# A change to a kernel

A Trainium2 kernel in raw Bass. Each change is traced through the code before it is run; then its result is given, and at the end why.

## The inputs

From the reference program:

~~~python
D_MODEL = 1024
BATCH = 1
SEQ = 512
DEPTH = 1
N_MIXERS = 2
N_ATTN_LAYERS = (DEPTH + N_MIXERS - 1) // N_MIXERS
N_FOURIER_LAYERS = DEPTH // N_MIXERS
N_DIFF_HEADS = 8
DIFF_HEAD_DIM = D_MODEL // N_DIFF_HEADS // 2
DIFF_V_DIM = 2 * DIFF_HEAD_DIM
Q_BLOCK = 128
N_FOURIER_GROUPS = 4
FOURIER_GROUP_DIM = D_MODEL // N_FOURIER_GROUPS
N_EXPERT_GROUPS = 4
EXPERTS_PER_GROUP = 4
N_EXPERTS = N_EXPERT_GROUPS * EXPERTS_PER_GROUP
EXPERT_TOP_K = 2
D_EXPERT = D_MODEL // 2
N_ADA = 6
ADA_INIT_SCALE = 0.5
EPS = 1e-6
DEPTH_2 = 2
N_ATTN_HEADS = 8
HEAD_DIM = D_MODEL // 16
ATTN_DIM = N_ATTN_HEADS * HEAD_DIM
FORGET_BIAS_MEAN = 3.0
POOL_WINDOWS = (2, 4, 8, 16)
N_POOL_GROUPS = len(POOL_WINDOWS)
POOL_GROUP_DIM = D_MODEL // 8
POOL_DIM = N_POOL_GROUPS * POOL_GROUP_DIM
EVEN_IN_DIM = 3 * ATTN_DIM + N_ATTN_HEADS + POOL_DIM
EVEN_MIX_DIM = ATTN_DIM + POOL_DIM
CONV_DIM = D_MODEL
CONV_WIDTH = 31
D_FF = 2816
FFN_CONV_WIDTH = 3
N_EVEN = (DEPTH_2 + 1) // 2
def setup_inputs(seed=0):
    out = dict(first_inputs(seed))
    for name, value in second_inputs(seed + 1).items():
        if name != "x":
            out[name + "_2"] = value
    return out
def setup_inputs(seed=0):
    import zlib
    import numpy as np
    out = dict(_drawn_inputs(seed))
    spreads = {}
    factors = {'norm_mix': 5.969,
     'norm_ffn': 4.306,
     'attn_lam_q1': 200.0,
     'attn_lam_k1': 53.16,
     'attn_lam_q2': 8.0,
     'attn_lam_k2': 8.0,
     'attn_subln': 6.316,
     'router_group_b': 8.0,
     'router_expert_b': 8.0,
     'even_q_norm_g_2': 6.118,
     'even_k_norm_g_2': 4.964,
     'odd_dw_b_2': 3.254,
     'odd_ln_b_2': 6.627,
     'ffn_conv_b_2': 3.172}
    for name, (base, spread) in spreads.items():
        noise = np.random.default_rng([zlib.crc32(name.encode()), seed]).standard_normal(out[name].shape)
        drawn = base * np.exp(spread * noise) if base else spread * noise
        out[name] = __import__('jax').numpy.asarray(drawn.astype(out[name].dtype))
    for name, factor in factors.items():
        out[name] = (out[name] * factor).astype(out[name].dtype)
    return out
~~~

## The kernel

This version passes the check below. Parts that the changes do not touch are left out, as marked.

~~~python
from contextlib import ExitStack
import concourse.bass as bass
from concourse import mybir
F32 = mybir.dt.float32
F32R = mybir.dt.float32r
I32 = mybir.dt.int32
U32 = mybir.dt.uint32
ALU = mybir.AluOpType
ACT = mybir.ActivationFunctionType
AX = mybir.AxisListType
P = 128
T = 512
NT = T // P
D = 1024
KC = D // P
H = 8
DH = 64
NE = 16
NG = 4
# ... lines 20 to 22 left out
FC = FF // P
WIN = (2, 4, 8, 16)
TAPS = 31
SLOTS = 4
AHEAD = 2
RING = 12
# ... lines 29 to 32 left out
MEAN = 6
SUMMED = KC - 2
LATE = 2
COPIES = 2 * NE - LATE
# ... lines 37 to 42 left out
A_GROUPS = 32 // SLOTS
STREAM_B = 180
POOL_TAPS = 9
SHIFTS = 4
GROUPS = P // 32
PE_SETS = 3
# ... lines 49 to 54 stand in the diff
ON_FRESH = (3, 5, 7, 9)
CONV_I = 24
LAM_INIT = 0.2
Q2, K2, U2, OUT2 = 4, 5, 6, 16
GSTEPS = NT * H
SPREAD_AFTER = {15: 4, 16: 5, 18: 6, 19: 7}
# ... lines 61 to 73 left out
CONST = Cols([("eps", 1), ("eps2", 1), ("one", 1), ("pick", NT * P), ("ident", P), ("upto", P), ("before", P), ("dist", 2 * T - P), ("causal", P),
# ... lines 75 to 81 left out
class Stream:
    def __init__(self, sem, name, src, raw, hi, lo, loaded=None, before=0):
        self.src, self.raw, self.hi, self.lo = src, raw, hi, lo
        self.loaded = [sem(f"{name}_loaded{s}") for s in range(SLOTS)] if loaded is None else loaded
        self.before = before
        self.hi_done = sem(f"{name}_hi_done")
        self.lo_done = sem(f"{name}_lo_done")
        self.used = sem(f"{name}_used")
    def load(self, sp, i, c, src_i=None):
        s = c % SLOTS
        j = i if src_i is None else src_i
        src = self.src[j:j + 1, s] if isinstance(j, int) else self.src[bass.ds(j, 1), s]
        sp.wait_ge(self.lo_done, i * SLOTS + (c + 1))
        sp.dma_start(self.raw[:, s, :], src).then_inc(self.loaded[s], 16)
    def split_hi(self, act, i, c):
        s = c % SLOTS
        act.wait_ge(self.loaded[s], i * 16 + (self.before + 16 * (c // SLOTS + 1)))
        act.wait_ge(self.used, i * SLOTS + (c + 1))
        act.activation(self.hi[:, s, :], self.raw[:, s, :], ACT.Copy).then_inc(self.hi_done, 1)
    def split_lo(self, dve, i, c):
        s = c % SLOTS
        dve.wait_ge(self.hi_done, i * SLOTS + (c + 1))
        dve.tensor_tensor(self.lo[:, s, :], self.raw[:, s, :], self.hi[:, s, :].bitcast(F32),
                          ALU.subtract).then_inc(self.lo_done, 1)
    def ready(self, pe, i, c):
# ... lines 107 to 112 left out
class ExpertStream:
    def __init__(self, sem, src, ring, hi, lo, loaded):
        self.src, self.ring, self.hi, self.lo = src, ring, hi, lo
        self.loaded = loaded
        self.hi_done = sem("m_hi_done")
        self.lo_done = sem("m_lo_done")
        self.used = sem("m_used")
    def load(self, sp, base, i, c):
        sp.wait_ge(self.lo_done, base + (c + 1))
        src = self.src[i:i + 1, c] if isinstance(i, int) else self.src[bass.ds(i, 1), c]
        sp.dma_start(self.ring[:, c], src).then_inc(self.loaded[c][0], 16)
    def split_hi(self, act, base, lap, c):
        loaded, before = self.loaded[c % RING]
        act.wait_ge(loaded, lap * 16 + (before + 16 * (c // RING + 1)))
        act.wait_ge(self.used, base + (c + 1))
        act.activation(self.hi[c % PARTS_M], self.ring[:, c % RING], ACT.Copy).then_inc(self.hi_done, 1)
    def split_lo(self, dve, base, c):
        dve.wait_ge(self.hi_done, base + (c + 1))
        dve.tensor_tensor(self.lo[c % PARTS_M], self.ring[:, c % RING], self.hi[c % PARTS_M].bitcast(F32),
                          ALU.subtract).then_inc(self.lo_done, 1)
    def ready(self, pe, base, c):
# ... lines 134 to 138 left out
def build(nc, a, out):
    ctx = ExitStack()
    with ctx:
        def sb(name, shape, dt=F32, stack=ctx):
            return stack.enter_context(nc.sbuf_tensor(name, shape, dt))
        def sem(name):
# ... lines 145 to 155 left out
        with ExitStack() as st:
            tmp = sb("tmp", [P, 4, T], stack=st)
# ... lines 158 to 172 left out
        std, rstd = junk[:, 0], junk[:, 1]
# ... lines 174 to 205 left out
        with ExitStack() as st:
# ... lines 207 to 220 left out
            r_kept = const[:, CONST["before"].start:CONST["before"].start + T]
            sel = const[:, CONST["before"].start:CONST["dist"].stop].rearrange("p (h c) -> p h c", h=H)
# ... lines 223 to 229 left out
        with ExitStack() as st:
            with ExitStack() as st2:
                act_out = sb("act_out", [P, KC, T], stack=st2)
            blocks = act_out[:].rearrange("p k (n c) -> p (k n) c", c=32)
            c_lo = sb("c_lo", [P, KC, T], F32R, stack=st)
            c_hi = sb("c_hi", [P, KC, T], F32R, stack=st)
            conv = sb("conv", [P, KC, T], stack=st)
# ... lines 237 to 242 stand in the diff
        with ExitStack() as st:
            with ExitStack() as st2:
                sb("h_tok_at", [P, KC * T], stack=st2)
                h_tok = sb("h_tok", [P, NT, D], stack=st2)
            y_tok = sb("y_tok", [P, 2, NT, D], stack=st)
            e_x0 = sb("e_x0", [P, D], stack=st)
# ... lines 249 to 256 left out
            e_y0 = sb("e_y0", [P, D], stack=st)
            m_hi = sb("m_hi", [P, PARTS_M - SLOTS, 1024], F32R, stack=st)
            m_lo = sb("m_lo", [P, PARTS_M - SLOTS, 1024], F32R, stack=st)
            e_x = [e_x0, sb("e_x1", [P, D], stack=st)]
            e_y = [e_y0, sb("e_y1", [P, D], stack=st)]
# ... lines 262 to 277 left out
            std_of = tmp[:, 0].rearrange("p (t c) -> p t c", t=NT)
# ... lines 279 to 285 left out
        h_dram = nc.dram_tensor("h_dram", (T, D), F32, kind="Internal").ap()
        s_dram = nc.dram_tensor("s_dram", (1, D), F32, kind="Internal").ap()
        y_dram = nc.dram_tensor("y_dram", (2 * T + LATE, D), F32, kind="Internal").ap()
        c_dram = nc.dram_tensor("c_dram", (H, T), F32, kind="Internal").ap()
        ps = ctx.enter_context(nc.psum_tensor("ps", [P, 8, T], F32))
        SSQ, RB = 7, 6
        def o_bank(h):
            return SSQ if h < 5 or h == H - 1 else h - 5
        def s_bank(g):
            return 0 if g >= CARRY else g % 2 * 2
        def p_bank(m):
# ... lines 297 to 302 stand in the diff
            return g // 8, g % 2, g % 8 // 2
        def turned_at(t):
            return (0, 2, 4, 0)[t]
        R_AT = 2 * P
        LAM_AT = T - 2
        STEPS = NT * H
# ... lines 309 to 312 left out
        def C(name, i=0, w=None):
            s = CONST[name]
            return const[:, s] if w is None else const[:, s.start + i:s.start + i + w]
        def PR(name, i=0, w=None):
            s = PARAM[name]
            return param[:, s] if w is None else param[:, s.start + i:s.start + i + w]
# ... lines 319 to 322 left out
        sa = Stream(sem, "a", a["w_a"], raw, w_hi, w_lo)
        def sems(names):
            return [sem(n) for n in names.split()]
        in_const, in_x, in_x1, in_param, in_c = sems("in_const in_x in_x1 in_param in_c")
        in_ada = [sem(f"in_ada{f}") for f in range(KC)]
        in_late = [sem(f"in_late{s}") for s in range(SLOTS)]
        sb_ = Stream(sem, "b", a["w_b"], raw, w_hi, w_lo, in_late, 16 * KC)
        fetched = [sem(f"fetched{s}") for s in range(2)]
        sm = ExpertStream(sem, a["w_m"], ring, [w_hi[:, s] for s in range(SLOTS)] + [m_hi[:, s] for s in range(PARTS_M - SLOTS)],
# ... lines 332 to 336 left out
        late_done = sem("late_done")
        x_new, sq_done, sq_free = sems("x_new sq_done sq_free")
        std_done, rstd_done, rms_step, rb_done = sems("std_done rstd_done rms_step rb_done")
        t_done, hhi_done, hlo_done = sems("t_done hhi_done hlo_done")
# ... lines 341 to 357 left out
        out_sem = sem("out_sem")
# ... lines 359 to 361 left out
        wf_done = sem("wf_done")
        f_step, f_exp = sems("f_step f_exp")
        negc_done, glu_zero = ones_done, rb_copied
        sel_done = sem("sel_done")
        c_stored, c_spread = in_c, y_loaded
        win_step, mix_step, mixed_done, pool_mm = sems("win_step mix_step mixed_done pool_mm")
        g_ck, g_nck, g_s, g_free, g_nm, g_exp, g_r, g_p = sems(
            "g_ck g_nck g_s g_free g_nm g_exp g_r g_p")
        g_tr, g_pt, g_o, g_hi, g_lo = sems("g_tr g_pt g_o g_hi g_lo")
        tap0, tap1, conv_done, silu2, gv_done, ghi_done, glo_done, down_done = sems(
            "tap0 tap1 conv_done silu2 gv_done ghi_done glo_done down_done")
# ... lines 373 to 378 stand in the diff
        def shifted_rows(p, g, first, sets):
            n = SHIFTS * (sets - 1) + T
            rows = glu[32 * g:32 * (g + 1), p, first:first + n]
            return shifted[:, p, g, 0:n], bass.AP(rows.tensor, rows.offset, [rows.ap[0], [1, SHIFTS], rows.ap[1]])
        block = ctx.enter_context(nc.Block())
        @block.sync
        def _(sp):
# ... lines 386 to 419 left out
            sp.dma_start(shift_read[:], s_dram.broadcast_to([P, D])).then_inc(shift_in, 16)
# ... lines 421 to 469 left out
            def shift_rows_of(q, p, first, sets, groups=GROUPS):
                sp.wait_ge(glu_done, q + 3)
                for g in range(groups):
                    sp.dma_start(*shifted_rows(p, g, first, sets)).then_inc(shifted_in[p], 16)
# ... lines 474 to 493 left out
        def _(act):
            norm = [0]
            def rms_square(n, j, k, ready=None, src=x, sem=x_new):
                if j == 0:
                    sqrt_table()
                if ready is not None:
                    act.wait_ge(sem, ready + j + 1)
                act.wait_ge(sq_free, KC * n + j + 1)
                act.activation(tmp[:, j % 4], src[:, k], ACT.Square).then_inc(sq_done, 1)
            def squares_of_both(ready):
                for j, k in enumerate(LAST_FIRST):
                    act.wait_ge(x_new, ready + j + 1)
                    act.wait_ge(sq_free, KC * 2 + max(4, 2 * j - 2))
                    act.activation(tmp[:, j % 4], x[:, k], ACT.Square).then_inc(sq_done, 1)
            def sqrt_table():
                act.activation(scrap[:, 0:1], ones[:, 0:1], ACT.Sqrt)
            def rms_squares(n, ready=None, src=x, order=range(KC), sem=x_new):
                for j, k in enumerate(order):
                    rms_square(n, j, k, ready, src, sem)
            def gained_hi(k, f, ready):
                act.wait_ge(x_new, ready + k + 1)
                act.activation(h_hi[:, k], x[:, k], ACT.Copy, scale=PR("ffn_norm", f * KC + k, 1)).then_inc(hhi_done, 1)
# ... lines 516 to 525 left out
            def rms_std(n):
                act.wait_ge(sq_free, 4 + KC * (n + 1))
                act.activation(std, ps[:, sum_bank(n), 0:P], ACT.Sqrt, bias=C("eps"), scale=1.0 / D).then_inc(std_done, 1)
# ... lines 529 to 579 left out
            def exps(g, half):
                act.wait_ge(nm_ready, g + 1)
                act.activation(at_p[:, g % 2 * 2 + half], at_p[:, g % 2 * 2 + half], ACT.Exp,
                               bias=at_nm[:, g % 2, half:half + 1],
# ... lines 584 to 734 left out
            def square_qk(i, key):
                bank = 5 if key else 3 if i else SSQ
# ... lines 737 to 739 left out
                act.activation(sq2[:, key], ps[:, bank], ACT.Square).then_inc(b_sq, 1)
            def ln_qk(i, key):
                act.wait_ge(b_ms, 2 * i + key + 1)
                bank = SSQ if i else 2 + key
                act.activation(sq2[:, key], ps[:, bank], ACT.Ln, bias=C("eps")).then_inc(b_ln, 1)
# ... lines 745 to 747 left out
            def evict_u(i):
                sb_.multiplied(act, 0, U2 + 3 * i)
                act.activation(u2[:, i, 16:], ps[:, 1], ACT.Copy).then_inc(u2_done, 1)
            def pooled_hi(g):
                act.wait_ge(pool_mm, g + 1)
                act.activation(a_hi[:, NG + g], ps[:, SSQ], ACT.Copy, scale=PR("pool_scale", g, 1)).then_inc(hhi_done, 1)
            def first_neg_c():
                act.wait_ge(g_ck, 1)
                act.activation(nck[:, 0], ps[:, 0], ACT.Copy).then_inc(g_nck, 1)
            def g_exps(g):
                n = (head_step(g)[2] + 1) * P
                act.wait_ge(g_nm, g + 1)
                act.activation(tmp[:, g % 4, 0:n], tmp[:, g % 4, 0:n], ACT.Exp, bias=at_nm[:, g % 2, 0:1],
                               accum_out=at_sum[:, g % 2, 0:1]).then_inc(g_exp, 1)
            def g_turned(g):
                n = head_step(g)[2] + 1
                act.wait_ge(g_tr, g + 1)
                if g >= 2:
                    act.wait_ge(g_o, g // 2)
                act.activation(pt2[:, g % 2, 0:n].rearrange("p k c -> p (k c)"), ps[:, 4, 0:n * P], ACT.Copy)\
                   .then_inc(g_pt, 1)
            def g_out_hi(both):
                i, q = both // NT, both % NT
                act.wait_ge(g_o, both + 1)
                act.activation(a_hi[:, i, q * P:(q + 1) * P], ps[:, RB, 0:P], ACT.Copy).then_inc(g_hi, 1)
# ... lines 773 to 824 left out
            def ffn_act(f, n, t_at, i0, c0):
                rms_std(n)
                sb_.split_hi(act, i0, c0 + AHEAD)
                def up(it, first):
                    for c in range(SLOTS):
# ... lines 830 to 834 left out
                        act.activation(tmp[:, c], ps[:, c], ACT.Identity,
                                       scale=PR_at("ffn_w", it, 6, 3 * p + (f * 2 + val) * 3 * FC + 2),
                                       bias=PR_at("ffn_b", it, 2, p + (f * 2 + val) * FC)).then_inc(tap0, 1)
                        if val:
                            act.wait_ge(conv_done, it * 4 + (f * 2 * FC + 4 + c))
                            act.activation(tmp[:, c - 1], tmp[:, c - 1], ACT.Silu).then_inc(silu2, 1)
                            act.wait_ge(gv_done, it * 2 + (f * FC + p + 1))
                            at = slice(p, p + 1) if first else bass.ds(it * 2 + p, 1)
                            act.activation(gv_hi[:, at], tmp[:, c:c + 1], ACT.Copy).then_inc(ghi_done, 1)
# ... lines 844 to 858 left out
            def conv_act(it, first, last=False):
                for c in range(SLOTS):
                    if first and c == 1:
                        sb_.split_hi(act, 22, 2 + c + AHEAD)
                    if c % 2:
# ... lines 864 to 866 left out
                        act.activation(sig[:, p], ps[:, c], ACT.Sigmoid).then_inc(sig_done, 1)
# ... lines 868 to 873 left out
                        act.activation(part[:, p], glu[:, p, 0:T], ACT.Identity, bias=PR_at("dw_b", it, 2, p),
                                       scale=PR_at("dw_w", it, 2 * TAPS, p * TAPS)).then_inc(prod_done, 1)
                        for j in range(1, POOL_TAPS):
                            if j in SPLIT_AT:
                                sb_.split_hi(act, it + 22, 2 + c + 3 + SPLIT_AT.index(j))
                            n = p * (POOL_TAPS - 1) + j - 1
                            act.wait_ge(part_step, it * (2 * POOL_TAPS - 2) + (n + 1))
                            act.activation(prod[:, n % 4], glu[:, p, j:j + T], ACT.Copy,
                                           scale=PR_at("dw_w", it, 2 * TAPS, p * TAPS + j)).then_inc(prod_done, 1)
            conv_act(0, True)
# ... lines 884 to 891 stand in the diff
                act.activation(act_out[:, k], tmp[:, k % 4], ACT.Silu, bias=PR("ln_b", k, 1)).then_inc(ln_silu, 1)
                act.wait_ge(ln_silu, k + 1)
                act.activation(c_hi[:, k], act_out[:, k], ACT.Copy).then_inc(hhi_done, 1)
            split_and_square(sb_, 26, 2, KC, 8, 5 * KC, 1, gain=1)
            ffn_act(1, 8, 6 * KC, 28, 2)
        @block.tensor
        def _(pe):
            def rms_sum(n, k, src=None):
                pe.wait_ge(sq_done, KC * n + k + 1)
                sum_of(tmp[:, k % 4] if src is None else src[:, k], 0, k == 0, k == KC - 1, bank=sum_bank(n))
            def sum_of(sq, at, first, end, by=None, bank=SSQ, free=True):
                for t in range(NT):
                    last = pe.matmul(ps[32 * t:32 * (t + 1), bank, at:at + P], ones[:, 0:32] if by is None else by, sq[:, t * P:(t + 1) * P],
                                     start=first, stop=end, skip_group_check=True, tile_position=(0, 32 * t))
                if free:
                    last.then_inc(sq_free, 1)
            def rms_three(n, j):
                if j == SUMMED - 1:
                    pe.wait_ge(sq_free, 4 + KC * n + SUMMED)
                    sum_of(squares_of(n), 0, True, False, bank=sum_bank(n), free=False)
# ... lines 912 to 932 stand in the diff
            def parts_made(k, at):
                pe.wait_ge(hlo_done, at + k + 1)
            def product(dst, w, k, first, last, src_hi=None, src_lo=None):
                hi, lo = w
                a_hi = h_hi[:, k] if src_hi is None else src_hi
                a_lo = h_lo[:, k] if src_lo is None else src_lo
                pe.matmul(dst, hi, a_hi, start=first, stop=False, skip_group_check=True)
                pe.matmul(dst, hi, a_lo, start=False, stop=False, skip_group_check=True)
                return pe.matmul(dst, lo, a_hi, start=False, stop=last, skip_group_check=True)
            def two_products(i, c, banks, at=None, stream=sb_, between=None, src=None):
                stream.ready(pe, i, c + 1)
                for k in range(KC):
# ... lines 945 to 948 left out
                    for n in range(2):
                        last = product(ps[:, banks + n], stream.parts(c + n, k), k, k == 0, k == KC - 1,
                                       *(() if src is None else (src[0][:, k], src[1][:, k])))
# ... lines 952 to 959 left out
            pe.sem_inc(sa.used, SLOTS)
            pe.sem_inc(sq_free, 4)
# ... lines 962 to 964 left out
            pe.wait_ge(rstd_done, 1)
# ... lines 966 to 1013 left out
            def turn_o(h):
                if h == 0:
                    pe.wait_ge(acc_free, 2 * H)
                elif h < 5 or h == H - 1:
                    pe.wait_ge(hlo_done, KC + min(h, 5))
# ... lines 1019 to 1298 left out
            def mean_square(i, key):
# ... lines 1300 to 1306 left out
                bank = SSQ if i else 2 + key
# ... lines 1308 to 1314 left out
            def running_sum():
                pe.wait_ge(f_step, 4)
                first = True
                for t in range(NT):
                    for j in range(t + 1):
                        last = pe.matmul(ps[:, RB, (NT + t) * H:(NT + t + 1) * H], C("upto") if j == t else ones[:],
                                         fl[:, 4, j * H:(j + 1) * H], start=first, stop=(j == t), skip_group_check=True)
                        first = False
# ... lines 1323 to 1373 left out
            def out_part(m, k, last_k=False):
                if m not in began:
# ... lines 1376 to 1378 left out
                    elif m == 3:
                        pe.wait_ge(hlo_done, 3 * KC + NG)
# ... lines 1381 to 1386 left out
                else:
                    pe.wait_ge(hlo_done, 3 * KC + k - NG + 1)
# ... lines 1389 to 1448 left out
            def ffn_pe(f, n, h_at, i0, c0):
                def statistics(k):
# ... lines 1451 to 1453 left out
                    if k == KC - 1:
                        pe.wait_ge(rstd_done, n + 1)
# ... lines 1456 to 1501 left out
            def taps(it, p, last=False):
# ... lines 1503 to 1506 left out
                pe.wait_ge(sq_done, q + (MEAN * KC - 1))
                pe.wait_ge(blocks_done, 1 + (2 if last else 1))
                for n in range(sets):
                    for g in range(GROUPS):
                        done = pe.matmul(ps[32 * g:32 * (g + 1), 4 + p], blocks[:, at + (g * sets + n)],
                                         shifted[:, p, g, SHIFTS * n:SHIFTS * n + T], start=(n == 0), stop=(n == sets - 1),
                                         skip_group_check=True, tile_position=(0, 32 * g))
                done.then_inc(pe_taps, 1)
            def chunk_pair(it, first):
                if first:
                    two_products(22, 2, 0, lambda k: 4 * KC + NG)
                for c in range(2 if first else 0, SLOTS):
                    sb_.ready(pe, it + 22, 2 + c)
# ... lines 1520 to 1523 left out
                    if c == 1:
                        taps(it - 1, 1)
                    if c == 3:
                        taps(it, 0, it == KC // 2 - 1)
            pe.sem_inc(pe_taps, 2)
# ... lines 1529 to 1552 stand in the diff
                                             op0=ALU.mult, op1=ALU.mult).then_inc(t_done, 1)
                def lo(k):
                    dve.wait_ge(hhi_done, h_at + k + 1)
                    if bias is None:
                        ins = dve.tensor_tensor(h_lo[:, k], tmp[:, k % 4], h_hi[:, k].bitcast(F32), ALU.subtract)
                    else:
                        ins = dve.scalar_tensor_tensor(out=h_lo[:, k], in0=tmp[:, k % 4], scalar=bias(k),
                                                       in1=h_hi[:, k].bitcast(F32), op0=ALU.add, op1=ALU.subtract)
                    ins.then_inc(hlo_done, 1)
# ... lines 1562 to 1570 left out
            dve.sem_inc(sa.lo_done, SLOTS)
# ... lines 1572 to 1575 left out
            dve.tensor_scalar(subln[:], PR("subln"), 1.0 - LAM_INIT, None, ALU.mult).then_inc(lam_step, 1)
# ... lines 1577 to 1584 left out
            for k in range(KC):
# ... lines 1586 to 1589 left out
                dve.scalar_tensor_tensor(out=scale1[:, k:k + 1], in0=mod[:, KC + k:KC + k + 1], scalar=1.0,
                                         in1=PR("norm_mix", k, 1), op0=ALU.add, op1=ALU.mult).then_inc(mod_done, 1)
                if k == 0:
                    dve.wait_ge(rb_done, 1)
                    dve.tensor_copy(rb_kept[:], ps[:, RB]).then_inc(rb_copied, 1)
# ... lines 1595 to 1597 left out
                dve.scalar_tensor_tensor(out=tmp[:, k % 4], in0=x[:, k], scalar=scale1[:, k:k + 1], in1=rb_kept[:],
                                         op0=ALU.mult, op1=ALU.mult).then_inc(t_done, 1)
                sa.split_lo(dve, 0, k)
                dve.wait_ge(hhi_done, k + 1)
                dve.scalar_tensor_tensor(out=h_lo[:, k], in0=tmp[:, k % 4], scalar=mod[:, k:k + 1],
                                         in1=h_hi[:, k].bitcast(F32), op0=ALU.add, op1=ALU.subtract).then_inc(hlo_done, 1)
# ... lines 1604 to 1609 left out
            dve.tensor_tensor(neg_lam[:, 0:1], lam_exp[:, 1:2], lam_exp[:, 0:1], ALU.subtract).then_inc(lam_step, 1)
            dve.wait_ge(lam_step, 4)
            dve.tensor_scalar(neg_lam[:, 1:2], neg_lam[:, 0:1], LAM_INIT, None, ALU.subtract).then_inc(lam_step, 1)
# ... lines 1613 to 1629 left out
            def combined(g):
# ... lines 1631 to 1634 left out
                dve.reciprocal(at_r[:, s], at_sum[:, s]).then_inc(r_ready, 1)
# ... lines 1636 to 1648 left out
            def roots_of_o(h0, h1, n):
                dve.wait_ge(o_std_done, n)
                dve.reciprocal(o_r[:, :, h0:h1], o_std[:, :, h0:h1]).then_inc(o_r_done, 1)
# ... lines 1652 to 1656 left out
            def o_lo(h):
                dve.wait_ge(hhi_done, KC + h + 1)
                dve.scalar_tensor_tensor(out=h_lo[:, h], in0=ps[:, o_bank(h)], scalar=subln[:, 0:1],
                                         in1=h_hi[:, h].bitcast(F32), op0=ALU.mult, op1=ALU.subtract)\
                   .then_inc(hlo_done, 1)
# ... lines 1662 to 1895 left out
            dve.tensor_scalar(rms_t[:, 3], ps[:, SSQ, 0:P], C("eps"), None, ALU.mult).then_inc(rms_step, 1)
# ... lines 1897 to 1936 left out
            def normed_qk(i, key):
                bank = 5 if key else 3 if i else SSQ
# ... lines 1939 to 1955 left out
            def g_biased(g):
# ... lines 1957 to 1971 left out
                dve.scalar_tensor_tensor(out=at_nm[:, g % 2, 0:1], in0=at_m[:, g % 2, 0:1], scalar=c, in1=c, op0=ALU.add,
                                         op1=ALU.subtract, reverse1=True).then_inc(g_nm, 1)
            def g_normed(g):
                n = (head_step(g)[2] + 1) * P
                dve.wait_ge(g_exp, g + 1)
                dve.reciprocal(at_r[:, g % 2, 0:1], at_sum[:, g % 2, 0:1]).then_inc(g_r, 1)
# ... lines 1978 to 1980 left out
            def g_out_lo(both):
                i, cols = both // NT, slice(both % NT * P, (both % NT + 1) * P)
                dve.wait_ge(g_hi, both + 1)
                dve.tensor_tensor(a_lo[:, i, cols], ps[:, RB, 0:P], a_hi[:, i, cols].bitcast(F32), ALU.subtract).then_inc(g_lo, 1)
# ... lines 1985 to 2014 left out
            def gained_lo(k, f, h_at):
                dve.wait_ge(hhi_done, h_at + k + 1)
                dve.scalar_tensor_tensor(out=h_lo[:, k], in0=x[:, k], scalar=PR("ffn_norm", f * KC + k, 1),
                                         in1=h_hi[:, k].bitcast(F32), op0=ALU.mult, op1=ALU.subtract).then_inc(hlo_done, 1)
# ... lines 2019 to 2031 left out
            def ffn_dve(f, n, h_at, i0, c0):
                rms_spread(n)
                sb_.split_lo(dve, i0, c0 + AHEAD)
                dve.sem_inc(t_done, KC)
                dve.wait_ge(rb_done, n + 1)
                dve.tensor_copy(r_kept, ps[:, RB]).then_inc(r_kept_done, 1)
# ... lines 2038 to 2043 left out
                def up(it, first):
                    for c in range(SLOTS):
# ... lines 2046 to 2051 left out
                        for tap in (1, 0):
# ... lines 2053 to 2055 left out
                            dve.scalar_tensor_tensor(
                                out=tmp[:, c, back:], in0=ps[:, c, 0:T - back],
                                scalar=PR_at("ffn_w", it, 6, 3 * p + (f * 2 + val) * 3 * FC + tap),
                                in1=tmp[:, c, back:], op0=ALU.mult, op1=ALU.add).then_inc(tap1 if tap else conv_done, 1)
                        if val:
                            dve.wait_ge(silu2, it * 2 + (f * FC + p + 1))
                            dve.wait_ge(conv_done, it * 4 + (f * 2 * FC + 4 + c + 1))
                            dve.tensor_tensor(tmp[:, c], tmp[:, c - 1], tmp[:, c], ALU.mult).then_inc(gv_done, 1)
# ... lines 2064 to 2079 left out
            dve.sem_inc(conv_done, 4)
            dve.sem_inc(glo_done, 2)
# ... lines 2082 to 2084 left out
            dve.sem_inc(glu_done, 2)
            rms_spread(5)
            sb_.split_lo(dve, 22, 2 + AHEAD)
            dve.wait_ge(rb_done, 6)
# ... lines 2089 to 2091 left out
            def taps_dve(it, p):
                q = it * 2 + p
                own, fresh = ps[:, 4 + p:5 + p], ps[:, RB:RB + 1]
                before = {}
                dve.wait_ge(pe_taps, q + 3)
                for n in range(DVE_TAPS):
                    j = TAPS - DVE_TAPS + n
                    on = n in ON_FRESH
                    if on in before:
                        dve.wait_ge(dve_tap, q * DVE_TAPS + (before[on] + 1))
                    elif on:
                        dve.wait_ge(part_done, q + 3)
                    acc = fresh if on else own
                    src = part[:, p:p + 1] if on and on not in before else acc
                    if n in LO_AT:
                        sb_.split_lo(dve, it + 22, 2 + p * 2 + 6 + LO_AT.index(n))
                    dve.scalar_tensor_tensor(out=at(conv, q) if n == ON_FRESH[-1] else acc, in0=glu[:, p:p + 1, j:j + T], scalar=PR_at("dw_w", it, 2 * TAPS, p * TAPS + j),
                                             in1=src, op0=ALU.mult, op1=ALU.add).then_inc(dve_tap, 1)
                    before[on] = n
                dve.wait_ge(dve_tap, (q + 1) * DVE_TAPS)
                dve.tensor_tensor(at(conv, q), at(conv, q), own, ALU.add).then_inc(sq_done, 1)
            def next_taps():
                q, p = KC - 2, 0
                dve.wait_ge(part_done, q + 3)
                dve.scalar_tensor_tensor(out=conv[:, q], in0=glu[:, p, TAPS - 2:TAPS - 2 + T], scalar=PR("dw_w", q * TAPS + TAPS - 2, 1),
                                         in1=part[:, p], op0=ALU.mult, op1=ALU.add).then_inc(dve_tap, 1)
                dve.wait_ge(pe_taps, q + 3)
                dve.scalar_tensor_tensor(out=ps[:, 4], in0=glu[:, p, TAPS - 1:TAPS - 1 + T], scalar=PR("dw_w", q * TAPS + TAPS - 1, 1),
# ... lines 2120 to 2125 stand in the diff
                dve.wait_ge(sq_done, MEAN * KC + KC - 1)
                for n in range(LAST_TAPS):
                    j = TAPS - LAST_TAPS + n
                    src, w, acc = glu[:, p, j:j + T], PR("dw_w", q * TAPS + j, 1), fresh[n % 2]
                    if n >= 2:
                        dve.wait_ge(dve_tap, before + n - 1)
                        ins = dve.scalar_tensor_tensor(out=conv[:, q] if n == LAST_TAPS - 1 else acc, in0=src, scalar=w, in1=acc,
                                                       op0=ALU.mult, op1=ALU.add)
                    elif n:
                        ins = dve.tensor_scalar(acc, src, w, None, ALU.mult)
# ... lines 2136 to 2144 stand in the diff
                for c in range(SLOTS):
                    if first and c == 1:
                        sb_.split_lo(dve, 22, 2 + c + AHEAD)
                    if c % 2:
                        p = c // 2
                        q = it * 2 + p
                        dve.wait_ge(sig_done, q + 1)
                        dve.wait_ge(part_done, q + 1)
                        dve.tensor_tensor(glu[:, p, TAPS - 1:], ps[:, c - 1], sig[:, p], ALU.mult).then_inc(glu_done, 1)
                        if first and p == 0:
# ... lines 2155 to 2158 left out
                        elif p:
                            taps_dve(it, 0)
                        elif not first:
                            taps_dve(it - 1, 1)
            conv_pair(0, True)
            with dve.Fori(1, KC // 2 - 1) as it:
# ... lines 2165 to 2187 stand in the diff
        def _(pool):
            def settle(slot):
                return pool.tensor_tensor(pool_carrier[:, slot:slot + 1], C("one"), C("one"), ALU.mult)
            def add_squares(n):
                total = squares_of(n)
                for j in range(1, SUMMED):
                    pool.wait_ge(sq_done, KC * n + j + 1)
                    if j > 1:
                        pool.wait_ge(sq_free, 4 + KC * n + j)
                    pool.tensor_tensor(total, tmp[:, 0] if j == 1 else total, tmp[:, j % 4], ALU.add).then_inc(sq_free, 2 if j == 1 else 1)
            pool.wait_ge(ada_step, 2 * 6)
            pool.memset(o[:, NT - 1], 0.0).then_inc(zeroed, 1)
            pool.sem_inc(idx_ready, 1)
# ... lines 2201 to 2240 left out
            with pool.Fori(0, n_rounds) as r:
                pool.wait_ge(slot_idx, r * 3 + 3)
                done = r * COPIES
# ... lines 2244 to 2270 left out
            def window(g, d):
                n, w = g * (g + 1) // 2 + d, 2 ** d
                src = u2[:, g] if d == 0 else win[:, g] if (g - d) % 2 else win_tmp[:]
# ... lines 2274 to 2287 left out
            pool.sem_inc(part_done, 2)
            pool.sem_inc(part_step, 4)
# ... lines 2290 to 2296 left out
            def summed(it, p):
                for j in range(1, POOL_TAPS):
                    n = p * (POOL_TAPS - 1) + j - 1
                    pool.wait_ge(prod_done, it * (2 * POOL_TAPS) + (p * POOL_TAPS + j + 1))
                    pool.wait_ge(part_step, it * (2 * POOL_TAPS - 2) + (n + 4))
                    pool.tensor_tensor(part[:, p], prod[:, n % 4], part[:, p], ALU.add).then_inc(part_step, 1)
                pool.wait_ge(part_step, it * (2 * POOL_TAPS - 2) + (p * (POOL_TAPS - 1) + (POOL_TAPS - 1) + 4))
                settle(p).then_inc(part_done, 1)
            with pool.Fori(0, KC // 2 - 1) as it:
# ... lines 2306 to 2311 stand in the diff
    p, c = np.arange(P)[:, None], np.arange(32)[None, :]
    w = w.reshape(TAPS, KC, GROUPS, 32)
    def of(q, first, sets):
        return w[first:first + SHIFTS * sets, q].reshape(sets, SHIFTS, GROUPS, 32).transpose(3, 1, 2, 0).reshape(P, -1)
    return np.concatenate([(p // SHIFTS == c).astype(np.float32)] + [of(q, POOL_TAPS, PE_SETS) for q in range(KC - 2)]
                          + [of(KC - 2, POOL_TAPS, NEXT_SETS), of(KC - 1, 0, LAST_SETS)], 1)
# ... lines 2318 to 2320 left out
def constants():
# ... lines 2322 to 2326 left out
    f[:, CONST["before"]] = p < c
# ... lines 2328 to 2419 left out
~~~

## The check

Each version is built for the chip and then run in the instruction-level simulator with its race detector on. The run must end, and the outputs must be finite and agree with the reference within bounds. A version can fail by a data race, a semaphore race, a deadlock, NaN or inf, wrong values, a read of memory that it has not written, or a refusal by the build. The simulator fills memory that was never written with NaN and refuses most reads of bytes that still belong to an earlier tile. The race detector takes semaphore waits and drains, with what follows from them, as order. Queue order serves between TensorE's matmuls and transposes, except in the row-tile case below; on another engine it does not order a compute instruction's write after an earlier compute instruction's read, whatever the distance. It also counts as data races, when nothing orders them, two engines on one PSUM bank and 32-partition quadrant, reads included; two matmuls from different row tiles of one tiling mode into one bank and quadrant; and two Pool instructions in which different Q7 cores both read or both write the same 16 partitions, the cores being counted from each operand's start partition. A wait on an engine's compute instruction covers its earlier compute instructions. Most reads of SBUF or PSUM bytes last written under another tensor's name are refused, padding included.

## Change 1, to the kernel above

~~~diff
--- before.py
+++ after.py
@@ -49,6 +49,7 @@
 NEXT_SETS = 5
 LAST_SETS = 6
 DVE_TAPS = TAPS - POOL_TAPS - SHIFTS * PE_SETS
+POOL_CENTRES, CENTRED, BEFORE_LAST = 4, [0, 4, 5, 1, 6, 2, 3, 7], 3
 LAST_TAPS = TAPS - SHIFTS * LAST_SETS
 SPLIT_AT = (4, 6)
 LO_AT = (4, 7)
@@ -237,6 +238,7 @@
             prod = sb("prod", [P, 4, T], stack=st)
             sig = sb("sig", [P, 2, T], stack=st)
             part = sb("part", [P, 2, T], stack=st)
+            m_kept, d_mean, d_mean_sq, d_var = sig[:, 0], part[:, 1, 0:P], part[:, 1, P:2 * P], part[:, 1, 2 * P:3 * P]
             shifted = sb("shifted", [P, 2, GROUPS, SHIFTS * (LAST_SETS - 1) + T], stack=st)
             glu = sb("glu", [P, 2, TAPS - 1 + T], stack=st)
             taps_w = sb("taps_w", [P, 32 + GROUPS * (PE_SETS * (KC - 2) + NEXT_SETS + LAST_SETS)], stack=st)
@@ -297,6 +299,8 @@
             return 2 + m if m < 2 else 4 + m % 2
         def squares_of(n):
             return {4: win_tmp[:, 0:T], 8: prod[:, 0]}[n]
+        def square_at(j):
+            return tmp[:, j] if j < 4 else prod[:, j - 4]
         def sum_bank(n):
             return 2 if n == 4 else SSQ
         def head_step(g):
@@ -373,6 +377,7 @@
         z_done, r_kept_done = sems("z_done r_kept_done")
         pe_taps = sem("pe_taps")
         taps_in, blocks_done = w2_in, sel_done
+        m_spread, d_squared, m_rows, d_new = g_tr, g_pt, g_nm, g_exp
         shifted_in = [sem(f"shifted_in{p}") for p in range(2)]
         sig_done, glu_done, dve_tap, prod_done, part_step, part_done, centred, ln_silu = sems(
             "sig_done glu_done dve_tap prod_done part_step part_done centred ln_silu")
@@ -884,8 +889,20 @@
             with act.Fori(1, KC // 2 - 1) as it:
                 conv_act(it, False)
             conv_act(KC // 2 - 1, False, True)
-            rms_squares(7, ready=0, src=conv, sem=centred)
-            rms_std(7)
+            sqrt_table()
+            act.wait_ge(m_spread, GSTEPS + 1)
+            act.activation(m_kept, ps[:, 0], ACT.Copy).then_inc(d_squared, 1)
+            for j, k in enumerate(CENTRED):
+                if k < POOL_CENTRES:
+                    act.wait_ge(d_new, GSTEPS + k + 1)
+                elif k < KC - 1:
+                    act.wait_ge(centred, k - POOL_CENTRES + 1)
+                else:
+                    act.wait_ge(sq_done, KC * (MEAN + 1))
+                act.activation(square_at(j), conv[:, k], ACT.Square).then_inc(d_squared, 1)
+            act.sem_inc(sq_done, KC)
+            act.wait_ge(m_rows, GSTEPS + 3)
+            act.activation(std, d_var, ACT.Sqrt, bias=C("eps")).then_inc(std_done, 1)
             sb_.split_hi(act, 26, 2 + AHEAD)
             for k in range(KC):
                 act.wait_ge(t_done, 5 * KC + k + 1)
@@ -912,21 +929,20 @@
                 elif j >= SUMMED:
                     pe.wait_ge(sq_done, KC * n + j + 1)
                     sum_of(tmp[:, j % 4], 0, False, j == KC - 1, bank=sum_bank(n))
-            def spread(rows, bank):
+            def spread(rows, bank, done=rb_done):
                 for t in range(NT):
                     last = pe.matmul(ps[:, bank, t * P:(t + 1) * P], C("pick", t * P, P), rows, start=True, stop=True,
                                      skip_group_check=True)
-                last.then_inc(rb_done, 1)
+                last.then_inc(done, 1)
             def unread(n):
                 for _ in range(n):
                     pe.matmul(ps[:, 2], C("ident"), const[:, 0:T], start=True, stop=True, skip_group_check=True)
             def rms_sums(n, src=None, first=0):
                 for k in range(first, KC):
-                    if k == KC - 1 and n != MEAN:
+                    if k == KC - 1:
                         unread(1)
                     rms_sum(n, k, src)
-                if n != MEAN:
-                    unread(2)
+                unread(2)
                 pe.wait_ge(rstd_done, n + 1)
                 spread(rstd, RB)
                 unread(4)
@@ -1529,24 +1545,32 @@
             chunk_pair(0, True)
             for it in range(1, KC // 2):
                 chunk_pair(it, False)
-            for k in range(KC - 2):
+            for k in range(KC - 1):
                 rms_sum(MEAN, k, conv)
             pe.wait_ge(glu_done, KC + 2)
-            unread(2)
+            unread(1)
+            pe.wait_ge(m_rows, GSTEPS + 1)
+            spread(rstd, 0, m_spread)
             taps(KC // 2 - 1, 1, True)
-            rms_sums(MEAN, src=conv, first=KC - 2)
-            rms_sums(7)
+            for j in range(KC):
+                if j == BEFORE_LAST:
+                    pe.wait_ge(sq_done, KC * (MEAN + 1))
+                    sum_of(conv[:, KC - 1], 0, True, True)
+                pe.wait_ge(d_squared, GSTEPS + 1 + j + 1)
+                sum_of(square_at(j), 0, j == 0, j == KC - 1, bank=1)
+            pe.wait_ge(rstd_done, MEAN + 1)
+            spread(d_mean, 3)
+            unread(1)
+            pe.wait_ge(rstd_done, 8)
+            spread(rstd, RB)
+            unread(4)
             project(26, 2, 5 * KC, 8, 5 * KC + NG)
             ffn_pe(1, 8, 6 * KC + NG, 28, 2)
         @block.vector
         def _(dve):
-            def rms_spread(n, mean=False):
-                if mean:
-                    dve.wait_ge(sq_free, 4 + KC * (n + 1))
-                    dve.tensor_scalar(rstd, ps[:, SSQ, 0:P], 1.0 / D, None, ALU.mult).then_inc(rstd_done, 1)
-                else:
-                    dve.wait_ge(std_done, n + 1 - (n > MEAN))
-                    dve.reciprocal(rstd, std).then_inc(rstd_done, 1)
+            def rms_spread(n):
+                dve.wait_ge(std_done, n + 1 - (n > MEAN))
+                dve.reciprocal(rstd, std).then_inc(rstd_done, 1)
             def normalise(h_at, gain, bias=None, after={}):
                 def chunk(k):
                     dve.scalar_tensor_tensor(out=tmp[:, k % 4], in0=x[:, k], scalar=gain(k), in1=ps[:, RB],
@@ -2120,6 +2144,8 @@
                                          in1=ps[:, 4], op0=ALU.mult, op1=ALU.add).then_inc(dve_tap, 1)
                 dve.wait_ge(dve_tap, q * DVE_TAPS + 2)
                 dve.tensor_tensor(conv[:, q], conv[:, q], ps[:, 4], ALU.add).then_inc(sq_done, 1)
+            def less_mean(k, bank=0):
+                dve.tensor_tensor(conv[:, k], conv[:, k], ps[:, bank], ALU.subtract).then_inc(centred, 1)
             def last_taps():
                 q, p, before = KC - 1, 1, (KC - 2) * DVE_TAPS + 2
                 fresh = ps[:, RB], ps[:, 4]
@@ -2136,9 +2162,18 @@
                     else:
                         ins = dve.tensor_scalar(acc, src, w, PR("dw_b", q, 1), ALU.mult, ALU.add)
                     ins.then_inc(dve_tap, 1)
+                    if n == 1:
+                        dve.wait_ge(sq_free, 4 + KC * MEAN + KC - 1)
+                        dve.tensor_scalar(rstd, ps[:, SSQ, 0:P], 1.0 / (D - P), None, ALU.mult).then_inc(m_rows, 1)
                 dve.wait_ge(dve_tap, before + LAST_TAPS)
                 dve.tensor_tensor(conv[:, q], conv[:, q], fresh[1], ALU.add).then_inc(dve_tap, 1)
+                dve.wait_ge(d_squared, GSTEPS + 1)
+                less_mean(POOL_CENTRES)
                 dve.wait_ge(dve_tap, before + LAST_TAPS + 1)
+                dve.tensor_tensor(conv[:, q], conv[:, q], ps[:, 0], ALU.subtract).then_inc(dve_tap, 1)
+                for k in range(POOL_CENTRES + 1, KC - 1):
+                    less_mean(k)
+                dve.wait_ge(dve_tap, before + LAST_TAPS + 2)
                 dve.wait_ge(pe_taps, q + 3)
                 dve.tensor_tensor(conv[:, q], conv[:, q], ps[:, 5], ALU.add).then_inc(sq_done, 1)
             def conv_pair(it, first, last=False):
@@ -2165,23 +2200,31 @@
                 conv_pair(it, False)
             conv_pair(KC // 2 - 1, False, True)
             last_taps()
-            rms_spread(MEAN, mean=True)
+            dve.wait_ge(sq_free, 4 + KC * (MEAN + 1))
+            dve.tensor_scalar(d_mean, ps[:, SSQ, 0:P], 1.0 / D, None, ALU.mult).then_inc(rstd_done, 1)
+            dve.wait_ge(rstd_done, MEAN + 1)
+            dve.tensor_tensor(d_mean_sq, d_mean, d_mean, ALU.mult).then_inc(m_rows, 1)
+            dve.wait_ge(m_rows, GSTEPS + 2)
+            dve.wait_ge(sq_free, 4 + KC * (MEAN + 2))
+            dve.scalar_tensor_tensor(out=d_var, in0=ps[:, 1, 0:P], scalar=1.0 / D, in1=d_mean_sq,
+                                     op0=ALU.mult, op1=ALU.subtract).then_inc(m_rows, 1)
+            rms_spread(7)
             dve.wait_ge(rb_done, MEAN + 1)
+            for k in range(2):
+                less_mean(k, 3)
+            dve.wait_ge(rb_done, 8)
             for k in range(KC):
-                dve.tensor_tensor(conv[:, k], conv[:, k], ps[:, RB], ALU.subtract).then_inc(centred, 1)
-            rms_spread(7)
+                if k >= 4:
+                    dve.wait_ge(ln_silu, k - 3)
+                dve.wait_ge(centred, KC - 1 - POOL_CENTRES + k + 1)
+                dve.scalar_tensor_tensor(out=tmp[:, k % 4], in0=conv[:, k], scalar=PR("ln_g", k, 1), in1=ps[:, RB],
+                                         op0=ALU.mult, op1=ALU.mult).then_inc(t_done, 1)
+                if k + 2 < KC:
+                    less_mean(k + 2, 3)
+                if k == 1:
+                    dve.wait_ge(hhi_done, 5 * KC + NG + 1)
+                    dve.tensor_tensor(c_lo[:, 0], act_out[:, 0], c_hi[:, 0].bitcast(F32), ALU.subtract).then_inc(hlo_done, 1)
             sb_.split_lo(dve, 26, 2 + AHEAD)
-            dve.wait_ge(rb_done, 8)
-            for k in range(KC + 2):
-                if k < KC:
-                    if k >= 4:
-                        dve.wait_ge(ln_silu, k - 3)
-                    dve.scalar_tensor_tensor(out=tmp[:, k % 4], in0=conv[:, k], scalar=PR("ln_g", k, 1), in1=ps[:, RB],
-                                             op0=ALU.mult, op1=ALU.mult).then_inc(t_done, 1)
-                if k >= 2:
-                    dve.wait_ge(hhi_done, 5 * KC + NG + k - 1)
-                    dve.tensor_tensor(c_lo[:, k - 2], act_out[:, k - 2], c_hi[:, k - 2].bitcast(F32), ALU.subtract)\
-                       .then_inc(hlo_done, 1)
             add_projected(26, 2, 1)
             ffn_dve(1, 8, 6 * KC + NG, 28, 2)
         @block.gpsimd
@@ -2306,6 +2349,13 @@
                 for p in range(2):
                     summed(it, p)
             summed(KC // 2 - 1, 0)
+            pool.wait_ge(d_squared, GSTEPS + 1)
+            for k in range(POOL_CENTRES):
+                pool.tensor_tensor(conv[:, k], conv[:, k], m_kept, ALU.subtract).then_inc(d_new, 1)
+            for k in range(1, KC):
+                pool.wait_ge(hlo_done, 5 * KC + NG + k)
+                pool.wait_ge(hhi_done, 5 * KC + NG + k + 1)
+                pool.tensor_tensor(c_lo[:, k], act_out[:, k], c_hi[:, k].bitcast(F32), ALU.subtract).then_inc(hlo_done, 1)
             add_squares(8)
 def tap_blocks(w):
     import numpy as np
~~~

### Trace

1. The hunks in order.
- Constants: `POOL_CENTRES` = 4, `CENTRED`, `BEFORE_LAST` = 3.
- Views: `m_kept` on `sig[:, 0]`; `d_mean`, `d_mean_sq`, `d_var` on the first three quarters of `part[:, 1]`.
- `square_at(j)`: `tmp` 0-3, then `prod` 0-3.
- Semaphore aliases: `m_spread`=g_tr, `d_squared`=g_pt, `m_rows`=g_nm, `d_new`=g_exp, all offset by GSTEPS = 4*8 = 32.
- ACT: copies bank 0 to `m_kept`, squares eight chunks in `CENTRED` order, adds KC to sq_done, takes `std` from `d_var`.
- PE helpers: `spread` gets a `done` argument; `rms_sums` loses its MEAN cases.
- PE tail: seven mean sums into SSQ (bank 7), `spread(rstd, 0)`, taps, a loop of eight square sums into bank 1 with one sum of conv[7] into SSQ, then spreads into bank 3 and RB (6).
- DVE: `rms_spread` loses its mean arm; `less_mean`, a mean row inside `last_taps`, subtractions, `d_mean`, `d_mean_sq`, `d_var`, and a new normalising loop.
- Pool: centres conv[0..3], then makes c_lo[1..7].

2. First mean. `rms_sum(MEAN, k, conv)` runs for k = 0..6, each waiting sq_done 48+k+1, and each `sum_of` adds 1 to sq_free. The base is 4 (`pe.sem_inc(sq_free, 4)`) plus 8 per earlier n, so 4+48 = 52. After seven sums sq_free is 59. DVE at n == 1 waits `4 + KC * MEAN + KC - 1` = 59 and scales by 1/(D-P) = 1/896, the channel count of seven chunks. It increments m_rows to 33, which PE awaits (`GSTEPS + 1`) before spreading. These counts agree.

3. Does that spread overwrite a bank still being read? Bank 0 was last read by the DVE glu products. PE waits `glu_done, KC + 2`, which covers them. ACT waits m_spread 33, copies bank 0, and raises d_squared to 33; DVE waits for 33 before its own reads of bank 0, so ACT and DVE do not meet in the bank. Closed by `pe.wait_ge(glu_done, KC + 2)` and, for the later reads, `dve.wait_ge(d_squared, GSTEPS + 1)`.

4. Are the new views written before use, and free? `m_kept` lies on `sig[:, 0]`, whose DVE readers precede m_rows 33 and therefore m_spread 33. Pool reads it after d_squared 33. `part[:, 1]` is last read by `taps_dve` for q = 5, and the dve_tap waits follow; Pool's final `summed(KC // 2 - 1, 0)` writes part[:, 0] only. Each d_ row is written before its reader. `prod` is overwritten by ACT only after d_new has been awaited, and Pool raises d_new after its last `summed`. No fault.

5. Squares. ACT order is k = 0,4,5,1,6,2,3,7. For k < 4 it waits d_new 32+k+1; for 4..6 it waits centred 1..3, issued by DVE as chunks 4, 5, 6; for 7 it waits sq_done 56. PE's j-th sum waits d_squared 33+j+1, which is the j-th square. The top-up `act.sem_inc(sq_done, KC)` comes after sq_done 56 has been seen, taking it to 64, where n = 8 starts. Counts agree.

6. Does `sum_of(conv[:, KC - 1], 0, True, True)` lose the seven earlier sums by start=True? After the common provisional mean is taken off, conv[0..6] sum to about zero across channels, so the remaining total is the sum over chunk 7 alone, itself less the same mean. 1/D of that is the residual mean. The variance is E[d²] minus its square, which is right algebraically. The overwrite is intended, and it follows DVE's earlier SSQ read by the m_rows wait.

7. Is the residual mean read after that sum? PE runs the loop:
- j = 0: square sum into bank 1, with `free=True` by default, so sq_free 59 to 60.
- j = 1: 61.
- j = 2: 62.
- j = 3: `if j == BEFORE_LAST:` waits sq_done 56, then sums conv[7] into SSQ, raising sq_free to 63; its own square sum makes 64.
- j = 7: 68.

DVE, after its last `conv[:, q]` add that raises sq_done to 56, issues `dve.wait_ge(sq_free, 4 + KC * (MEAN + 1))`, that is 60, then reads `ps[:, SSQ, 0:P]` into `d_mean`. The value 60 is reached by the j = 0 square sum, whereas the conv[7] sum delivers 63.

8. Does some other wait order DVE behind the conv[7] sum? Between the sq_done increment and the read, DVE has only the wait for 60. PE starts the conv[7] matmuls only after the same sq_done increment, and by then has already issued the increments for 60, 61 and 62. Earlier DVE waits (pe_taps q+3, d_squared 33) refer to work before the loop. The next wait, 68, stands after the read. Nothing closes it.

9. What does this access pair amount to? PE writes bank 7 in all four 32-partition quadrants, columns 0..127, while DVE reads the same bytes. The Trainium skill's PSUM page says TensorE writing and VectorE reading one bank and quadrant at once is a collision that hardware does not arbitrate. Both hang off the same sq_done increment with no order between them. On an unlucky schedule DVE also takes the provisional sum of seven chunks. The missing order holds on every schedule.

10. Remaining counts. `d_var` waits 4 + 8*8 = 68, the total of 52 + 8 + 8, so bank 1 is complete. m_rows reaches 34, then 35, as ACT waits. rb_done is 7 after `spread(d_mean, 3)` and 8 after RB; both DVE waits match. centred: 3 from `last_taps`, then k+1 more, and `KC - 1 - POOL_CENTRES + k + 1` = 4 + k matches.

11. Any cycle? PE at j = 3 needs DVE's last add, which needs pe_taps (issued before the loop) and d_squared 33 (ACT's copy). ACT at j = 0..2 needs Pool's conv[0] and DVE's chunks 4 and 5. No circle. For the c_lo handover, DVE makes c_lo[0] and raises hlo_done to 5*KC + NG + 1; Pool awaits that for k = 1, then its own increments. All operands there are SBUF, legal for Pool; the PSUM subtractions stay on DVE.

12. Weighing. Steps 2-6, 10 and 11 close. Step 7 stands: the wait for 60 predates moving the conv[7] sum behind three square sums. Wrong values are a possible consequence, but the unordered PE write and DVE read of bank 7 come first. The forecast is a data race on the SSQ bank at the `d_mean` read.

Verdict before the run: it fails with a data race (chance of passing: 4 in 100).

### Result

The version failed with a data race.

~~~text
PsumBankConflict: PSUM bank conflict (core 0): PE WRITE(ps) and the earlier DVE READ(ps) both use PSUM bank 7, partitions 0-31, and nothing orders them: the earlier instruction is DVE instruction #1522 and engine PE is only synchronized with DVE instructions through #1521.
Prior Instruction I-10997 : DVE TensorScalarPtr wait:S[sq_free]>=60 out=[dt.float32@part_set+512:[[1024, 128], [1, 128]]] in=[dt.float32@ps_set+3584:[[4096, 128], [1, 128]], 0.0009765625] op0=AluOpType.mult reverse0=False op1=AluOpType.bypass reverse1=False apply_transpose=False is_tensor_scalar_addr=False is_scalar_tensor_tensor=False is_tensor_tensor_scan=False negate_second_output=False  update:S[rstd_done]++1
Current Instruction I-7722 :  PE Matmult wait:S[sq_done]>=56 out=[dt.float32@ps_set+3584:[[4096, 32], [1, 128]]] in=[dt.float32@conv_set+3584:[[4096, 128], [1, 128]], dt.float32@ones_set:[[128, 128], [1, 32]]] start_tensor_calc=True stop_tensor_calc=True tile_size=(128, 32) tile_position=(0, 0) 
~~~

## Trying a fix

Step 7 of the trace found this fault. DVE instruction #1522 (I-10997) reads bank 7 on `sq_free>=60`, while PE Matmult I-7722 writes it after `sq_done>=56`; PE knows DVE only through #1521. The wait must name 63, the count which the `conv[:, KC - 1]` sum delivers.

~~~diff
--- before.py
+++ after.py
@@ -2201,5 +2201,5 @@
             conv_pair(KC // 2 - 1, False, True)
             last_taps()
-            dve.wait_ge(sq_free, 4 + KC * (MEAN + 1))
+            dve.wait_ge(sq_free, 4 + KC * (MEAN + 1) + BEFORE_LAST)
             dve.tensor_scalar(d_mean, ps[:, SSQ, 0:P], 1.0 / D, None, ALU.mult).then_inc(rstd_done, 1)
             dve.wait_ge(rstd_done, MEAN + 1)
~~~

Seven mean sums leave 59, three square sums make 62 and the conv[7] sum makes 63, so the read follows all its matmuls. PE reaches that sum without needing `d_mean`, so the longer wait adds no cycle, and the later wait for 68 is unchanged. The remaining risk is a second race that the first hid, in left-out lines or in the handovers of `part`, `prod` and bank 3; the printed counts show none. Chance of passing: 90 in 100.

The patched version passed the check.

The pass confirms the longer wait in the simulator; the patched version was not run on a chip. The patch cures the fault and keeps the whole change, giving up only the too-early read of `ps[:, SSQ, 0:P]`. "The wait must name 63" is too strong: 64 to 68 would also come after the conv[7] sum. Another place is `BEFORE_LAST` = 0, where that sum makes 60, but then the first three square sums wait for `sq_done` 56.

## Why change 1 failed

Where the increments of a semaphore are one engine's compute increments, as TensorE's of `sq_free` are here, a wait for at least a count orders only what the first increment to reach that count covers. Before the change the eighth mean sum was itself the 60th count, so the same wait was exact.

The deciding rules are the bank rule of the check and the increment arithmetic in the code. A chip could be harmed: by the Trainium skill's PSUM page the colliding reader mostly gets wrong data. A read that came first would take the seven-chunk sum (not run on a chip).

The trace in hindsight. The forecast before the first run was right. Steps 7 and 8 decided it, and they hold. One slip in step 8 changes nothing: 68 is not the very next wait, since DVE's waits for `rstd_done` 7 and `m_rows` 34 come before it, but both are on DVE's own increments and also stand after the read. The starting value of 32 for the reused g_ semaphores in steps 2, 3, 5 and 10 rests on left-out lines, as does part of step 4 on the last `conv_pair`. The pass of the patched version, which differs only in the wait, settles for the simulator the doubts about the mean algebra, the reused views and a cycle. No second fault showed.

To carry over. When a sum is moved behind other instructions that increment the same semaphore, recount which increment meets each old threshold, since the wait may now be satisfied by an earlier, unrelated sum.
